# A change to a kernel

A Trainium2 kernel in Tile. Each change is traced through the code before it is run; then its result is given, and at the end why.

## The inputs

From the reference program:

~~~python
D_MODEL = 2048
BATCH = 1
SEQ = 256
DEPTH = 2
HEAD_DIM = 64
N_Q_HEADS = 16
N_KV_HEADS = 4
Q_PER_KV = N_Q_HEADS // N_KV_HEADS
ATTN_WIDTH = N_Q_HEADS * HEAD_DIM
KV_WIDTH = N_KV_HEADS * HEAD_DIM
WINDOW = 128
BLOCK = 128
ROPE_THETA = 10000.0
SGU_GROUPS = 8
SGU_GROUP_DIM = 128
SGU_WIDTH = SGU_GROUPS * SGU_GROUP_DIM
CHUNK = 128
N_BRANCHES = 2
D_FF = ((-(-8 * D_MODEL // 3) + 255) // 256) * 256
IN_WIDTH = ATTN_WIDTH + 2 * KV_WIDTH + 2 * SGU_WIDTH + N_BRANCHES * D_MODEL
EPS = 1e-6
kernel_name = "hybrid_gated_swa_sgu_block"
_drawn_inputs = setup_inputs
def setup_inputs(seed: int = 0) -> dict:
    key = jax.random.key(seed)
    ks = jax.random.split(key, 17)
    D = D_MODEL
    def nrm(k, shape, scale):
        return jax.random.normal(k, shape, jnp.float32) * scale
    return {
        "x": nrm(ks[0], (BATCH, SEQ, D), 1.0),
        "mix_norm": 1.0 + nrm(ks[1], (DEPTH, D), 0.02),
        "w_in": nrm(ks[2], (DEPTH, D, IN_WIDTH), D ** -0.5),
        "q_norm": 1.0 + nrm(ks[3], (DEPTH, HEAD_DIM), 0.02),
        "k_norm": 1.0 + nrm(ks[4], (DEPTH, HEAD_DIM), 0.02),
        "sinks": nrm(ks[5], (DEPTH, N_Q_HEADS), 0.5),
        "sgu_ln_g": 1.0 + nrm(ks[6], (DEPTH, SGU_WIDTH), 0.02),
        "sgu_ln_b": nrm(ks[7], (DEPTH, SGU_WIDTH), 0.02),
        "w_spatial": nrm(ks[8], (DEPTH, SGU_GROUPS, CHUNK, CHUNK), 0.5 * CHUNK ** -0.5),
        "b_spatial": 1.0 + nrm(ks[9], (DEPTH, SGU_GROUPS, CHUNK), 0.02),
        "w_attn_branch": nrm(ks[10], (DEPTH, ATTN_WIDTH, D), ATTN_WIDTH ** -0.5),
        "w_sgu_branch": nrm(ks[11], (DEPTH, SGU_WIDTH, D), SGU_WIDTH ** -0.5),
        "w_out": nrm(ks[12], (DEPTH, D, D), D ** -0.5),
        "ffn_norm": 1.0 + nrm(ks[13], (DEPTH, D), 0.02),
        "w_gate": nrm(ks[14], (DEPTH, D, D_FF), D ** -0.5),
        "w_up": nrm(ks[15], (DEPTH, D, D_FF), D ** -0.5),
        "w_down": nrm(ks[16], (DEPTH, D_FF, D), D_FF ** -0.5),
    }
def setup_inputs(seed=0):
    import zlib
    import numpy as np
    out = dict(_drawn_inputs(seed))
    spreads = {}
    factors = {'mix_norm': 4.044,
     'q_norm': 8.0,
     'k_norm': 8.0,
     'sinks': 197.044,
     'sgu_ln_g': 24.456,
     'sgu_ln_b': 24.146,
     'b_spatial': 5.525,
     'ffn_norm': 10.292}
    for name, (base, spread) in spreads.items():
        noise = np.random.default_rng([zlib.crc32(name.encode()), seed]).standard_normal(out[name].shape)
        drawn = base * np.exp(spread * noise) if base else spread * noise
        out[name] = __import__('jax').numpy.asarray(drawn.astype(out[name].dtype))
    for name, factor in factors.items():
        out[name] = (out[name] * factor).astype(out[name].dtype)
    return out
~~~

## The kernel

This version passes the check below. Parts that the changes do not touch are left out, as marked.

~~~python
from contextlib import ExitStack
import concourse.bass as bass
import concourse.tile as tile
from concourse import mybir
from concourse.masks import make_identity
from concourse._compat import with_exitstack
F32 = mybir.dt.float32
F32R = mybir.dt.float32r
AF = mybir.ActivationFunctionType
ALU = mybir.AluOpType
AX = mybir.AxisListType
P = 128
NT = 2
S = P * NT
D = 2048
DEPTH = 2
# ... lines 17 to 19 left out
QW = NQ * HD
KVW = NKV * HD
G = 8
SW = G * P
FF = 5632
CW = 512
# ... lines 26 to 40 stand in the diff
def hybrid_trunk(ctx: ExitStack, tc: tile.TileContext, x, mix_norm, w_in, q_norm, k_norm, sinks,
                 sgu_ln_g, sgu_ln_b, w_spatial, b_spatial, w_attn_branch, w_sgu_branch, w_out,
                 ffn_norm, w_gate, w_up, w_down, cosine, sine, out):
# ... lines 44 to 56 stand in the diff
    def nm(s):
        uid[0] += 1
        return f"{s}_{uid[0]}"
    def slot(shape, dt=F32, name="s"):
        return big.tile(shape, dt, tag="s4", name=nm(name))
    def temp(shape=(P, CW), name="t"):
# ... lines 63 to 116 stand in the diff
    stream = Stream()
    steps = []
# ... lines 119 to 126 stand in the diff
            with tc.issue_after(stream.last.ins):
                fn()
    xs = const.tile([P, NT, D], F32, name="xs")
    for c in range(NCH):
        for t in range(NT):
            nc.sync.dma_start(xs[:, t, c * CW:(c + 1) * CW],
                              x[0, t * P:(t + 1) * P, c * CW:(c + 1) * CW])
        stream.load(LOAD_BY[c])
# ... lines 135 to 141 left out
    nc.scalar.activation(table, warm[:, :1], AF.Copy)
    pw_ = ps_at.tile([P, P], F32, tag="at", name="pwarm")
    for i in range(N_WARM):
        nc.tensor.matmul(pw_, warm, warm, start=True, stop=True)
    pf = ps_at.tile([P, CW], F32, tag="at", name="pf")
    nc.tensor.transpose(pf[:, :16], first_rows, ident[:16, :16])
    first_cols = const.tile([P, 16], F32, name="first_cols")
    nc.vector.tensor_copy(first_cols, pf[:, :16])
    neg_half = const.tile([P, 24], F32, name="neg_half")
    nc.gpsimd.memset(neg_half, -0.5)
    def bcast(dst, row):
# ... lines 153 to 217 stand in the diff
            self.ss = [tiny(NCH, f"ss{t}", 2) for t in range(NT)]
            self.units = [None] * NCH
        def squares(self, c):
            for t in range(NT):
# ... lines 222 to 230 stand in the diff
                v = tiny(1, f"var{t}", 2)
                nc.vector.tensor_reduce(out=v, in_=self.ss[t], axis=AX.X, op=ALU.add)
                nc.vector.tensor_scalar(out=v, in0=v, scalar1=1.0 / D, scalar2=EPS, op0=ALU.mult, op1=ALU.add)
                r_ = tiny(1, f"rstd{t}", 2)
                rsqrt(r_, v, 1)
                rh = tiny(1, f"rhalf{t}", 2)
                nc.vector.tensor_scalar(out=rh, in0=r_, scalar1=0.5, scalar2=None, op0=ALU.mult)
                rr = tiny(1, f"rr{t}", 2)
                nc.vector.tensor_tensor(out=rr, in0=r_, in1=rh, op=ALU.mult)
                self.r.append(r_)
                self.rh.append(rh)
                self.rr.append(rr)
    norm = Norm(first_cols)
    norm.unit(0, True)
    stream.split(W_SPLIT)
    after(1, lambda: norm.unit(1, True))
    after(3, lambda: norm.unit(2, True))
    after(5, lambda: norm.unit(3, True))
    for c in range(NCH):
        after(3 + c, lambda c=c: norm.squares(c))
    after(7, lambda: norm.finish())
    mask = const.tile([P, S], F32, name="mask")
# ... lines 253 to 261 left out
    NB = DEPTH * D // P
    NV = 2 * NB + DEPTH * G
# ... lines 264 to 268 left out
    def mix_cols(l):
        return vcols[:, l * 16:(l + 1) * 16]
    def ffn_cols(l):
        return vcols[:, NB + l * 16:NB + (l + 1) * 16]
    def columns():
        pv = ps_tr.tile([P, CW], F32, tag="tr", name="pv")
        nc.tensor.transpose(pv[:, :NV], vrows, ident[:NV, :NV])
        nc.vector.tensor_copy(vcols, pv[:, :NV])
    after(11, columns)
    H2 = HD // 2
    class Layer:
        def __init__(self, l):
            self.l = l
            self.wr = [None] * 2
            self.gn = lay.tile([P, 2, HD], F32, tag="gn", name=f"gn{l}")
            bcast(self.gn[:, 0, :], q_norm[l])
# ... lines 285 to 292 stand in the diff
                self.wr[i] = wr_ = temp((P, 4, P), "wsraw")
                eng.dma_start(wr_, w_spatial[l, 4 * i:4 * i + 4].rearrange("g i j -> i g j"))
# ... lines 295 to 302 stand in the diff
        def tables(self):
            l, gn = self.l, self.gn
            self.nsnk = lay.tile([P, NQ], F32, tag="nsnk", name=f"nsnk{l}")
            nc.vector.tensor_scalar(out=self.nsnk, in0=self.snk, scalar1=-1.0, scalar2=None, op0=ALU.mult)
            nc.vector.tensor_scalar(out=gn[:, 0, :], in0=gn[:, 0, :], scalar1=HD ** -0.5, scalar2=None, op0=ALU.mult)
            self.rope = []
            for i in range(2):
                ca = lay.tile([P, NT, 2, H2], F32, tag=f"ca{i}", name=f"ca{l}_{i}")
                sa = lay.tile([P, NT, 2, H2], F32, tag=f"sa{i}", name=f"sa{l}_{i}")
                for t in range(NT):
                    for hf in range(2):
                        g_same = gn[:, i, hf * H2:(hf + 1) * H2]
                        g_other = gn[:, i, (1 - hf) * H2:(2 - hf) * H2]
                        nc.vector.tensor_tensor(out=ca[:, t, hf, :], in0=cs[:, t, :], in1=g_same, op=ALU.mult)
                        nc.vector.scalar_tensor_tensor(out=sa[:, t, hf, :], in0=sn[:, t, :],
                                                       scalar=-1.0 if hf == 0 else 1.0, in1=g_other,
# ... lines 319 to 325 stand in the diff
                    nc.tensor.transpose(pw[:, g, :], self.wr[b][:, g, :], ident)
                nc.vector.tensor_copy(self.wsT[:, 4 * b:4 * b + 4, :], pw)
    layer = [None] * DEPTH
# ... lines 329 to 339 stand in the diff
    class Attention:
        def __init__(self, pl):
            self.pl = pl
            self.qT = [None] * 2
            self.att = [None] * 2
            self.attT = [None] * 2
            self.live = {}
        def rotate(self, src, n, rope, outs):
            ca, sa = rope
            v3 = src.rearrange("p t (n d) -> p t n d", d=HD)
            sq = slot([P, NT, n, HD], name="sq")
            rq = tiny(NT * n, "rq")
            def norms():
                nc.scalar.activation(sq.rearrange("p t n d -> p t (n d)"), src, AF.Square)
                ssq = tiny(NT * n, "ssq")
                nc.vector.tensor_reduce(out=ssq, in_=sq.rearrange("p t n d -> p (t n) d"), axis=AX.X, op=ALU.add)
                nc.vector.tensor_scalar(out=ssq, in0=ssq, scalar1=1.0 / HD, scalar2=EPS, op0=ALU.mult, op1=ALU.add)
                rsqrt(rq, ssq, NT * n)
            def scaled():
                nc.vector.tensor_tensor(
                    out=v3, in0=v3, op=ALU.mult,
                    in1=rq.rearrange("p (t n) -> p t n", n=n).unsqueeze(3).to_broadcast([P, NT, n, HD]))
            def swapped():
                for hf in range(2):
                    nc.vector.tensor_tensor(
                        out=sq[:, :, :, hf * H2:(hf + 1) * H2], in0=v3[:, :, :, (1 - hf) * H2:(2 - hf) * H2],
                        in1=sa[:, :, hf, :].unsqueeze(2).to_broadcast([P, NT, n, H2]), op=ALU.mult)
            def straight():
                nc.vector.tensor_tensor(
                    out=v3, in0=v3, op=ALU.mult,
                    in1=ca.rearrange("p t a h -> p t (a h)").unsqueeze(2).to_broadcast([P, NT, n, HD]))
            def joined():
                for o in (outs or [v3]):
                    nc.vector.tensor_tensor(out=o, in0=v3, in1=sq, op=ALU.add)
            for i, step in enumerate((norms, scaled, swapped, straight, joined)):
                after(1 + i, step)
        def keys(self, kv):
            self.kv = kv
# ... lines 378 to 395 stand in the diff
            snk, nsnk = self.pl.snk, self.pl.nsnk
            pr = slot([P, 2, 2, S], name="pr")
            for j in range(2):
                pscore = ps_at.tile([P, 2, S], F32, tag="at", name=nm("psc"))
                for i in range(2):
                    pair = 2 * g + i
                    nc.tensor.matmul(pscore[:, i, :nk],
                                     self.qT[pair // 4][j * HD:(j + 1) * HD, pair % 4, t * P:(t + 1) * P],
                                     self.kT[j * HD:(j + 1) * HD, g, :nk], start=True, stop=True)
                nc.vector.tensor_tensor(out=pr[:, :, j, :nk], in0=pscore[:, :, :nk],
                                        in1=mk.unsqueeze(1).to_broadcast([P, 2, nk]), op=ALU.add)
# ... lines 407 to 410 left out
            nc.vector.scalar_tensor_tensor(out=nm_, in0=mx, scalar=-1.0, in1=nsnk[:, 4 * g:4 * g + 4],
                                           op0=ALU.mult, op1=ALU.min)
            es = tiny(4, "es")
            nc.vector.tensor_tensor(out=es, in0=nm_, in1=snk[:, 4 * g:4 * g + 4], op=ALU.add)
# ... lines 415 to 419 left out
            nc.vector.tensor_tensor(out=den, in0=den, in1=es, op=ALU.add)
            rd = tiny(4, "rd")
            nc.vector.reciprocal(out=rd, in_=den)
            after(5, lambda: self.weights(t, g, pr4, rd))
        def weights(self, t, g, pr4, rd):
            pT = []
            for kb in range(t + 1):
                pt = ps_tr.tile([P, 4, P], F32, tag="tr", name=nm("ppt"))
                for h in range(4):
                    nc.tensor.transpose(pt[:, h, :], pr4[:, h, kb * P:(kb + 1) * P], ident)
                pT_ = temp((P, 4, P), "pT")
                nc.scalar.activation(pT_, pt, AF.Copy)
                pT.append(pT_)
            after(3, lambda: self.values(t, g, pT, rd))
        def values(self, t, g, pT, rd):
            po = ps_at.tile([P, 4, HD], F32, tag="at", name=nm("po"))
            for h in range(4):
                for kb in range(t + 1):
                    nc.tensor.matmul(po[:, h, :], pT[kb][:, h, :],
                                     self.kv[:, kb, KVW + g * HD:KVW + (g + 1) * HD],
# ... lines 440 to 443 left out
    class Spatial:
        def __init__(self, pl, nrm):
            self.pl, self.nrm = pl, nrm
            self.vt, self.sguT = [None] * 2, [None] * 2
        def gelu(self, ps, dst, t):
# ... lines 449 to 455 left out
            nc.vector.scalar_tensor_tensor(out=dst[:, t, :], in0=sq, scalar=1.0, in1=xh,
                                           op0=ALU.add, op1=ALU.mult)
        def v(self, c, ps):
            self.vt[c] = vt = slot([P, NT, CW], name="v")
            for t in range(NT):
                after(1 + t, lambda t=t: self.gelu(ps, vt, t))
                after(4 + 3 * t, lambda t=t: self.center(c, t))
        def center(self, c, t):
# ... lines 464 to 471 left out
            nc.vector.tensor_scalar(out=ve, in0=mv2[:, :, 1], scalar1=EPS, scalar2=None, op0=ALU.add)
            rv = tiny(4, "rv")
            rsqrt(rv, ve, 4)
            for g in range(4):
                nc.vector.tensor_scalar(out=vt[:, t, g * P:(g + 1) * P], in0=vt[:, t, g * P:(g + 1) * P],
                                        scalar1=mv[:, 2 * g:2 * g + 1], scalar2=rv[:, g:g + 1],
                                        op0=ALU.subtract, op1=ALU.mult)
            sl = slice(c * CW, (c + 1) * CW)
            nc.vector.tensor_tensor(out=vt[:, t, :], in0=vt[:, t, :], in1=self.pl.lng[:, sl], op=ALU.mult)
            nc.vector.tensor_tensor(out=vt[:, t, :], in0=vt[:, t, :], in1=self.pl.lnb[:, sl], op=ALU.add)
        def u(self, c, ps):
            ut = slot([P, NT, CW], name="u")
            for t in range(NT):
                after(1 + t, lambda t=t: self.gelu(ps, ut, t))
            for b in range(2):
                after(12 + 3 * b, lambda b=b: self.mix(c, b, ut))
            after(20 + 16 * c, lambda: transposed(self.sguT, c, ut))
        def mix(self, c, b, ut):
            pg = ps_at.tile([P, 2, NT, P], F32, tag="at", name=nm("psg"))
            for i in range(2):
                g = 4 * c + 2 * b + i
                o = (2 * b + i) * P
                nc.tensor.matmul(pg[:, i], self.pl.wsT[:, g, :], self.vt[c][:, :, o:o + P], start=True, stop=True)
            for i in range(2):
                g = 4 * c + 2 * b + i
                o = (2 * b + i) * P
                u = ut[:, :, o:o + P]
# ... lines 499 to 590 stand in the diff
def kernel(**inputs):
    import numpy as _np
    import concourse.bacc as _bacc
    import concourse.tile as _tile
    from concourse import mybir as _mybir
# ... lines 596 to 598 left out
    def give(name, a):
        arrays[f"in_{name}_dram"] = a
        args.append(nc.dram_tensor(f"in_{name}_dram", a.shape, _mybir.dt.from_np(a.dtype), kind="ExternalInput").ap())
    for name in _INS:
        give(name, _np.ascontiguousarray(inputs[name]))
    pos = _np.arange(S, dtype=_np.float32)
# ... lines 605 to 608 left out
    for i, (shape, dtype) in enumerate(_OUTS):
        dt = _mybir.dt.from_np(_np.dtype(dtype))
        args.append(nc.dram_tensor(f"out_{i}_dram", shape, dt, kind="ExternalOutput").ap())
# ... lines 612 to 615 left out
~~~

## The check

Each version is built for the chip and then run in the instruction-level simulator with its race detector on. The run must end, and the outputs must be finite and agree with the reference within bounds. A version can fail by a data race, a semaphore race, a deadlock, NaN or inf, wrong values, a read of memory that it has not written, or a refusal by the build. The simulator fills memory that was never written with NaN and refuses most reads of bytes that still belong to an earlier tile. Tile gives a tile its slot at its first write; tiles of one tag take their slots in the order in which the code first writes them, while other ready work may be reordered; a deadlock over slots is found when the kernel is built.

## Change 1, to the kernel above

~~~diff
--- before.py
+++ after.py
@@ -26,15 +26,19 @@
 NCH = D // CW
 EPS = 1e-6
 B = 32
-W_LOAD = 5
-W_SPLIT = 3
+CW2 = 2 * CW
+W_LOAD = 4
+W_SPLIT = 5
 N_WARM = 8
-TT = 1
+N_BIG = 23
+G_WAIT = 8
 K_TURN = 7
 Q_TURN = 7
-Q_FIRST = 12
-Q_STEP = 5
-LOAD_BY = (1, 3, 4, 4)
+Q_FIRST = 19
+Q_STEP = 4
+LOAD_BY = (1, 1, 2, 2)
+ROUNDS = ((0, 1, 2, 3), (4, 5, 6, 7), (8, 9, 10))
+M_OUT, M_FFN, M_DOWN = 1, 1, 1
 GELU_A = 0.044715
 GELU_C = 0.7978845608028654
 @with_exitstack
@@ -44,13 +48,13 @@
     nc = tc.nc
     const = ctx.enter_context(tc.tile_pool(name="const", bufs=1))
     lay = ctx.enter_context(tc.tile_pool(name="lay", bufs=1))
-    big = ctx.enter_context(tc.tile_pool(name="big", bufs=29))
-    wraw = ctx.enter_context(tc.tile_pool(name="wraw", bufs=4))
-    wsp = ctx.enter_context(tc.tile_pool(name="wsp", bufs=3))
-    tmp = ctx.enter_context(tc.tile_pool(name="tmp", bufs=5))
-    turned = ctx.enter_context(tc.tile_pool(name="turned", bufs=TT))
+    big = ctx.enter_context(tc.tile_pool(name="big", bufs=N_BIG))
+    wraw = ctx.enter_context(tc.tile_pool(name="wraw", bufs=W_LOAD))
+    wsp = ctx.enter_context(tc.tile_pool(name="wsp", bufs=W_SPLIT))
+    tmp = ctx.enter_context(tc.tile_pool(name="tmp", bufs=4))
+    turned = ctx.enter_context(tc.tile_pool(name="turned", bufs=1))
     small = ctx.enter_context(tc.tile_pool(name="small", bufs=4))
-    ps_acc = ctx.enter_context(tc.tile_pool(name="ps_acc", bufs=4, space=bass.MemoryType.PSUM))
+    ps_acc = ctx.enter_context(tc.tile_pool(name="ps_acc", bufs=1, space=bass.MemoryType.PSUM))
     ps_tr = ctx.enter_context(tc.tile_pool(name="ps_tr", bufs=2, space=bass.MemoryType.PSUM))
     ps_at = ctx.enter_context(tc.tile_pool(name="ps_at", bufs=2, space=bass.MemoryType.PSUM))
     uid = [0]
@@ -63,54 +67,113 @@
         return tmp.tile(list(shape), F32, tag="t2", name=nm(name))
     def tiny(n, name, bufs=None):
         return small.tile([P, n], F32, tag=f"{name}{n}", name=nm(name), bufs=bufs)
-    def cols_of(w_ap, n):
-        return [w_ap[:, j * CW:(j + 1) * CW] for j in range(n)]
     O_KV, O_U, O_V, O_GATE = QW, QW + 2 * KVW, QW + 2 * KVW + SW, QW + 2 * KVW + 2 * SW
     NF = FF // CW
-    chunks = []
+    PRODUCTS = ("11", "t1", "t2", "22", "t3", "21", "t4")
+    class Job:
+        def __init__(self, cols, units=None, m=0):
+            self.cols = cols
+            self.wide = cols[0].shape[1] == CW2
+            self.pair = self.wide or len(cols) == 2
+            self.units = units if units is not None else list(range(cols[0].shape[0] // CW))
+            self.m = m
+            self.steps = []
+    jobs, loads, parts = [], [], []
+    def load_of(job, u, h=None):
+        ks = slice(u * CW, (u + 1) * CW) if h is None else slice(u * CW + h * 2 * P, u * CW + (h + 1) * 2 * P)
+        loads.append((job, [c[ks, :].rearrange("(k p) n -> p k n", p=P) for c in job.cols]))
+        return len(loads) - 1
+    def add_job(cols, units=None, m=0):
+        job = Job(cols, units, m)
+        jobs.append(job)
+        held = {}
+        for u in job.units[:m]:
+            held[u] = load_of(job, u, 0), load_of(job, u, 1)
+        for i, name in enumerate(PRODUCTS if m else ()):
+            for n, u in enumerate(job.units[:m]):
+                a, b = held[u]
+                v = {"11": (a, 0), "12": (a, 1), "21": (b, 0), "22": (b, 1)}
+                src, total = {"11": ("11", None), "22": ("22", None), "21": ("21", None),
+                              "t1": ("11", ("12", "11")), "t2": ("11", ("22", "11")),
+                              "t3": ("12", ("22", "12")), "t4": ("11", ("21", "11"))}[name]
+                parts.append((v[src], total and (v[total[0]], v[total[1]])))
+                job.steps.append((name, u, n == m - 1))
+        for u in job.units[m:]:
+            if not job.pair:
+                a = load_of(job, u)
+                for h in range(2):
+                    parts.append(((a, h), None))
+                    job.steps.append(("whole", u, (h, 0)))
+            else:
+                for h in range(2):
+                    a = load_of(job, u, h)
+                    for c in range(2):
+                        parts.append(((a, c), None))
+                        job.steps.append(("whole", u, (h, c)))
     for l in range(DEPTH):
         wl = w_in[l]
-        for o in (O_KV, 0, CW, O_V, O_V + CW, O_U, O_U + CW):
-            chunks.append(wl[:, o:o + CW])
-        chunks += cols_of(wl[:, O_GATE:O_GATE + D], NCH)
-        chunks += cols_of(w_attn_branch[l], NCH)
-        for j in range(NCH):
-            chunks.append(wl[:, O_GATE + D + j * CW:O_GATE + D + (j + 1) * CW])
-            chunks.append(w_sgu_branch[l, :, j * CW:(j + 1) * CW])
-        chunks += cols_of(w_out[l], NCH)
-        for f in range(NF):
-            chunks.append(w_gate[l, :, f * CW:(f + 1) * CW])
-            chunks.append(w_up[l, :, f * CW:(f + 1) * CW])
-        chunks += cols_of(w_down[l], NCH)
-    halves = [(w, h) for w in chunks for h in range(w.shape[0] // (2 * P))]
+        add_job([wl[:, O_KV:O_KV + CW]])
+        for o in (0, O_V, O_U, O_GATE, O_GATE + CW2):
+            add_job([wl[:, o:o + CW2]])
+        for o in (0, CW2):
+            add_job([w_attn_branch[l, :, o:o + CW2]])
+        for o in (0, CW2):
+            add_job([wl[:, O_GATE + D + o:O_GATE + D + o + CW2]])
+            add_job([w_sgu_branch[l, :, o:o + CW2]])
+        for o in (0, CW2):
+            add_job([w_out[l, :, o:o + CW2]], m=M_OUT)
+        for fs in ROUNDS:
+            for f in fs[::2]:
+                if f + 1 < NF:
+                    for w in (w_gate, w_up):
+                        add_job([w[l, :, f * CW:(f + 2) * CW]], m=M_FFN)
+                else:
+                    add_job([w[l, :, f * CW:(f + 1) * CW] for w in (w_gate, w_up)], m=M_FFN)
+            for o in (0, CW2):
+                add_job([w_down[l, :, o:o + CW2]], units=list(fs), m=M_DOWN)
     class Stream:
         def __init__(self):
             self.raws, self.parts = [], []
             self.at = 0
         def load(self, upto):
-            while len(self.raws) < min(upto, len(halves)):
-                w, h = halves[len(self.raws)]
-                raw = wraw.tile([P, 2, CW], F32, tag="raw", name=nm("raw"))
-                src = w[2 * h * P:2 * (h + 1) * P, :].rearrange("(k p) n -> p k n", p=P)
-                if self.raws:
-                    self.loaded = nc.sync.dma_start(raw, src)
+            while len(self.raws) < min(upto, len(loads)):
+                job, srcs = loads[len(self.raws)]
+                raw = wraw.tile([P, 2 * CW2], F32, tag="raw", name=nm("raw"))
+                if not job.pair:
+                    v = raw.rearrange("p (h k n) -> p h k n", h=2, n=CW)
+                    views = [v[:, h] for h in range(2)]
+                    for h in range(2):
+                        src = srcs[0][:, 2 * h:2 * h + 2]
+                        for k in range(2) if not self.raws else (None,):
+                            ks = slice(0, 2) if k is None else slice(k, k + 1)
+                            self.loaded = nc.sync.dma_start(views[h][:, ks], src[:, ks])
                 else:
-                    for i in range(2):
-                        self.loaded = nc.sync.dma_start(raw[:, i:i + 1], src[:, i:i + 1])
-                self.raws.append(raw)
+                    v = raw.rearrange("p (k c n) -> p k c n", c=2, n=CW)
+                    views = [v[:, :, c] for c in range(2)]
+                    if job.wide:
+                        self.loaded = nc.sync.dma_start(raw.rearrange("p (k n) -> p k n", n=CW2), srcs[0])
+                    else:
+                        for c in range(2):
+                            self.loaded = nc.sync.dma_start(views[c], srcs[c])
+                self.raws.append(views)
         def split(self, upto):
-            while len(self.parts) < min(upto, len(halves)):
-                raw = self.raws[len(self.parts)]
+            while len(self.parts) < min(upto, len(parts)):
+                (i, j), total = parts[len(self.parts)]
+                self.load(i + 1)
+                raw = self.raws[i][j]
+                if total is not None:
+                    (ia, ja), (ib, jb) = total
+                    nc.vector.tensor_tensor(out=raw, in0=self.raws[ia][ja], in1=self.raws[ib][jb], op=ALU.subtract)
                 hi = wsp.tile([P, 2, CW], F32R, tag="hi", name=nm("whi"))
                 lo = wsp.tile([P, 2, CW], F32R, tag="lo", name=nm("wlo"))
                 one = len(self.parts) < 2
-                for i in ([slice(0, 1), slice(1, 2)] if one else [slice(0, 2)]):
-                    nc.scalar.activation(hi[:, i, :], raw[:, i, :], AF.Copy)
-                    self.last = nc.vector.tensor_tensor(out=lo[:, i, :], in0=raw[:, i, :], in1=hi[:, i, :].bitcast(F32),
-                                            op=ALU.subtract)
+                for k in ([slice(0, 1), slice(1, 2)] if one else [slice(0, 2)]):
+                    nc.scalar.activation(hi[:, k, :], raw[:, k, :], AF.Copy)
+                    self.last = nc.vector.tensor_tensor(out=lo[:, k, :], in0=raw[:, k, :],
+                                                        in1=hi[:, k, :].bitcast(F32), op=ALU.subtract)
                 self.parts.append((hi, lo))
         def next(self):
-            self.load(self.at + W_LOAD)
+            self.load(parts[self.at][0][0] + W_LOAD)
             self.split(self.at + W_SPLIT)
             self.at += 1
             return self.parts[self.at - 1]
@@ -119,8 +182,8 @@
     slot_no = [0]
     def after(n, fn):
         steps.append((slot_no[0] + n, fn))
-    def tick():
-        slot_no[0] += 1
+    def tick(n=1):
+        slot_no[0] += n
         due = [s for s in steps if s[0] <= slot_no[0]]
         steps[:] = [s for s in steps if s[0] > slot_no[0]]
         for _, fn in sorted(due, key=lambda s: s[0]):
@@ -153,65 +216,156 @@
         nc.gpsimd.dma_start(dst, row.unsqueeze(0).to_broadcast([P, row.shape[0]]))
     def rsqrt(dst, src, n):
         nc.gpsimd.tensor_tensor(out=dst, in0=src, in1=neg_half[:, :n], op=ALU.pow)
-    def product(units):
-        ps = [ps_acc.tile([P, CW], F32, tag="acc", name=nm("acc")) for _ in range(NT)]
-        n = 2 * len(units)
-        for h in range(n):
+    banks = [0, 1, 2, 3]
+    job_no = [0]
+    def acc(b):
+        return ps_acc.tile([P, CW], F32, tag=f"acc{b}", name=nm("acc"))
+    def three(ps, a, b, hi, lo, first, last):
+        nc.tensor.matmul(ps, a, hi, start=first, stop=False, skip_group_check=True)
+        nc.tensor.matmul(ps, a, lo, start=False, stop=False, skip_group_check=True)
+        nc.tensor.matmul(ps, b, hi, start=False, stop=last, skip_group_check=True)
+    def run(units, done):
+        job = jobs[job_no[0]]
+        job_no[0] += 1
+        own = [acc(b) for b in (banks if job.pair else banks[:2])]
+        if job.m:
+            a, e, x, y = own
+            ps = [[x, y], [e, a]]
+            banks[:] = [banks[2], banks[3], banks[1], banks[0]]
+            into = {"11": a, "t1": e, "t2": a, "22": e, "t3": a, "21": x, "t4": y}
+            begun = {id(x), id(y)}
+            held = {}
+        elif job.pair:
+            ps = [own[:2], own[2:]]
+            begun = set()
+        else:
+            ps = [own]
+            banks[:] = banks[2:] + banks[:2]
+            begun = set()
+        left = [sum(1 for s in job.steps if s[0] == "whole" and s[2][1] == c) for c in range(len(ps))]
+        def kept(name, src):
+            held[name] = temp(name=name)
+            nc.scalar.activation(held[name], src, AF.Copy)
+        for n, (name, u, at) in enumerate(job.steps):
             hi, lo = stream.next()
-            uh, ul = units[h // 2]
+            unit = units[u]
+            if name != "whole":
+                p = into[name]
+                for k in range(2):
+                    ah, al = unit.block(name, k)
+                    three(p, ah, al, hi[:, k, :], lo[:, k, :], id(p) not in begun, at and k == 1)
+                    begun.add(id(p))
+                if at:
+                    with tc.high_priority():
+                        if name == "11":
+                            nc.scalar.activation(x, a, AF.Copy)
+                        elif name == "t1":
+                            kept("p5", e)
+                        elif name == "t2":
+                            kept("u2", a)
+                        elif name == "22":
+                            nc.vector.tensor_tensor(out=e, in0=e, in1=held["u2"], op=ALU.add)
+                        elif name == "t3":
+                            nc.scalar.activation(y, a, AF.Copy)
+                            nc.vector.tensor_tensor(out=a, in0=a, in1=held["p5"], op=ALU.add)
+                if n < len(job.steps) - 1:
+                    tick(0.5)
+                continue
+            h, c = at
+            left[c] -= 1
             for t in range(NT):
+                p = ps[c][t]
                 for kk in range(2):
-                    k = 2 * (h % 2) + kk
-                    a, b = uh[:, k, t * P:(t + 1) * P], ul[:, k, t * P:(t + 1) * P]
-                    first = h == 0 and kk == 0
-                    last = h == n - 1 and kk == 1
-                    nc.tensor.matmul(ps[t], a, hi[:, kk, :], start=first, stop=False)
-                    nc.tensor.matmul(ps[t], a, lo[:, kk, :], start=False, stop=False)
-                    nc.tensor.matmul(ps[t], b, hi[:, kk, :], start=False, stop=last)
-            if h < n - 1:
-                tick()
-        return ps
-    def turn(dst, src):
-        iv = src.rearrange("p t (k j c) -> p t k j c", j=4, c=B)
-        ov = dst.rearrange("p k (t i c) -> p t k i c", t=NT, c=B)
-        def blocks(j):
-            for i in range(4):
-                nc.vector.transpose(ov[j * B:(j + 1) * B, :, :, i, :], iv[i * B:(i + 1) * B, :, :, j, :])
-        blocks(0)
-        for j in range(1, 4):
-            after(j, lambda j=j: blocks(j))
-    def transposed(units, c, src, scale=None, cols=None, on_pe=False):
-        uh = slot([P, 4, S], F32R, "uh")
-        ul = slot([P, 4, S], F32R, "ul")
-        def parts(k0, n, src_t):
+                    k = 2 * h + kk
+                    three(p, unit.hi[:, k, t * P:(t + 1) * P], unit.lo[:, k, t * P:(t + 1) * P], hi[:, kk, :], lo[:, kk, :],
+                          id(p) not in begun, left[c] == 0 and kk == 1)
+                    begun.add(id(p))
+            if left[c] == 0:
+                done(c, ps[c])
+            tick()
+    class Unit:
+        def __init__(self, sums):
+            self.hi = slot([P, 4, S], F32R, "uh")
+            self.lo = slot([P, 4, S], F32R, "ul")
+            if sums:
+                self.shi = slot([P, 4, 2, P], F32R, "sh")
+                self.slo = slot([P, 4, 2, P], F32R, "sl")
+        def block(self, name, k):
+            if name in ("11", "21", "t4"):
+                kk, t = {"11": (k, 0), "21": (2 + k, 0), "t4": (2 + k, 1)}[name]
+                return tuple(w[:, kk, t * P:(t + 1) * P] for w in (self.hi, self.lo))
+            i = {"t1": 0, "t2": 1, "t3": 2, "22": 3}[name]
+            return self.shi[:, i, k, :], self.slo[:, i, k, :]
+    def flat(v):
+        return v.rearrange("p a b -> p (a b)") if len(v.shape) == 3 else v.rearrange("p a b c -> p (a b c)")
+    def gathered(dst, src):
+        blk = turned.tile([P, NT, CW], F32, tag="blk", name=nm("blk"))
+        for t in range(NT):
+            nc.vector.transpose(blk[:, t, :], src[:, t, :])
+        iv = blk.rearrange("p t (k j c) -> p j k t c", j=4, c=B)
+        ov = dst.rearrange("p k (t i c) -> p i k t c", t=NT, c=B)
+        for i in range(4):
+            for j in range(4):
+                nc.gpsimd.dma_start(ov[j * B:(j + 1) * B, i], iv[i * B:(i + 1) * B, j])
+    def transposed(units, c, src, scale=None, cols=None, on_pe=False, sums=False):
+        unit = Unit(sums)
+        def scaled(k):
+            return (scale or 1.0) if cols is None else cols[:, k:k + 1]
+        def plain(k0, n, src_t):
             step = n if cols is None else 1
             for k in range(0, n, step):
-                g = (scale or 1.0) if cols is None else cols[:, k0 + k:k0 + k + 1]
-                nc.scalar.activation(uh[:, k0 + k:k0 + k + step, :], src_t[:, k:k + step, :], AF.Copy, scale=g)
+                nc.scalar.activation(unit.hi[:, k0 + k:k0 + k + step, :], src_t[:, k:k + step, :], AF.Copy,
+                                     scale=scaled(k0 + k))
             for k in range(0, n, step):
-                g = (scale or 1.0) if cols is None else cols[:, k0 + k:k0 + k + 1]
                 kk = slice(k0 + k, k0 + k + step)
                 nc.vector.scalar_tensor_tensor(
-                    out=ul[:, kk, :].rearrange("p k s -> p (k s)"),
-                    in0=src_t[:, k:k + step, :].rearrange("p k s -> p (k s)"), scalar=g,
-                    in1=uh[:, kk, :].bitcast(F32).rearrange("p k s -> p (k s)"), op0=ALU.mult, op1=ALU.subtract)
+                    out=flat(unit.lo[:, kk, :]), in0=flat(src_t[:, k:k + step, :]), scalar=scaled(k0 + k),
+                    in1=flat(unit.hi[:, kk, :].bitcast(F32)), op0=ALU.mult, op1=ALU.subtract)
+        def two(hi, lo, full):
+            nc.scalar.activation(hi, full, AF.Copy)
+            nc.vector.tensor_tensor(out=flat(lo), in0=flat(full), in1=flat(hi.bitcast(F32)), op=ALU.subtract)
+        def combined(f):
+            s4 = turned.tile([P, 4, 2, P], F32, tag="blk", name=nm("s4"))
+            a11, a12, a21, a22 = (f[:, 2 * h:2 * h + 2, t * P:(t + 1) * P] for t in range(2) for h in range(2))
+            for i, (p, q, op) in enumerate(((a21, a22, ALU.add), (s4[:, 0], a11, ALU.subtract),
+                                            (a11, a21, ALU.subtract), (a12, s4[:, 1], ALU.subtract))):
+                nc.vector.tensor_tensor(out=s4[:, i], in0=p, in1=q, op=op)
+            two(unit.hi, unit.lo, f)
+            two(unit.shi, unit.slo, s4)
+            units[c] = unit
         if on_pe:
+            f = turned.tile([P, 4, S], F32, tag="tt", name=nm("tt")) if sums else None
             for b in range(2):
                 pt = ps_tr.tile([P, 2, S], F32, tag="tr", name=nm("pt"))
                 for kk in range(2):
                     k = 2 * b + kk
                     for t in range(NT):
                         nc.tensor.transpose(pt[:, kk, t * P:(t + 1) * P], src[:, t, k * P:(k + 1) * P], ident)
-                parts(2 * b, 2, pt)
-            units[c] = (uh, ul)
+                if sums:
+                    step = 2 if cols is None else 1
+                    for k in range(0, 2, step):
+                        nc.scalar.activation(f[:, 2 * b + k:2 * b + k + step, :], pt[:, k:k + step, :], AF.Copy,
+                                             scale=scaled(2 * b + k))
+                else:
+                    plain(2 * b, 2, pt)
+            if sums:
+                combined(f)
+            units[c] = unit
             return
         tt = turned.tile([P, 4, S], F32, tag="tt", name=nm("tt"))
         def done():
-            parts(2, 2, tt[:, 2:4])
-            units[c] = (uh, ul)
-        turn(tt, src)
-        after(4, lambda: parts(0, 2, tt))
-        after(5, done)
+            if sums:
+                if cols is not None or scale is not None:
+                    for k in range(4) if cols is not None else (None,):
+                        kk = slice(0, 4) if k is None else slice(k, k + 1)
+                        nc.scalar.activation(tt[:, kk], tt[:, kk], AF.Copy, scale=scaled(k))
+                combined(tt)
+            else:
+                plain(0, 2, tt[:, 0:2])
+                plain(2, 2, tt[:, 2:4])
+            units[c] = unit
+        gathered(tt, src)
+        after(G_WAIT, done)
     class Norm:
         def __init__(self, cols):
             self.cols = cols
@@ -222,9 +376,9 @@
                 junk = temp(name="junk")
                 nc.scalar.activation(junk, xs[:, t, c * CW:(c + 1) * CW], AF.Square,
                                      accum_out=self.ss[t][:, c:c + 1])
-        def unit(self, c, on_pe=False):
+        def unit(self, c, on_pe=False, sums=False):
             transposed(self.units, c, xs[:, :, c * CW:(c + 1) * CW], cols=self.cols[:, 4 * c:4 * c + 4],
-                       on_pe=on_pe)
+                       on_pe=on_pe, sums=sums)
         def finish(self):
             self.r, self.rh, self.rr = [], [], []
             for t in range(NT):
@@ -285,8 +439,6 @@
             bcast(self.gn[:, 1, :], k_norm[l])
             self.snk = lay.tile([P, NQ], F32, tag="snk", name=f"snk{l}")
             bcast(self.snk, sinks[l])
-            self.lng = lay.tile([P, SW], F32, tag="lng", name=f"lng{l}")
-            self.lnb = lay.tile([P, SW], F32, tag="lnb", name=f"lnb{l}")
         def fetch(self, i, eng):
             l = self.l
             if i < 2:
@@ -295,8 +447,13 @@
                 nc.gpsimd.affine_select(wr_, wr_, pattern=[[0, 4], [-1, P]], base=0, channel_multiplier=1,
                                         compare_op=ALU.is_ge, fill=0.0)
             else:
-                dst, row = ((self.lng, sgu_ln_g), (self.lnb, sgu_ln_b))[i - 2]
+                dst = slot([P, SW], name="ln")
+                row = (sgu_ln_g, sgu_ln_b)[i - 2]
                 eng.dma_start(dst, row[l].unsqueeze(0).to_broadcast([P, SW]))
+                if i == 2:
+                    self.lng = dst
+                else:
+                    self.lnb = dst
         def fetch_behind(self, i):
             with tc.issue_after(stream.loaded.ins):
                 self.fetch(i, nc.sync)
@@ -319,7 +476,7 @@
                                                        op0=ALU.mult, op1=ALU.mult)
                 self.rope.append((ca, sa))
         def spatial(self):
-            self.wsT = lay.tile([P, G, P], F32, tag="wsT", name=f"wsT{self.l}")
+            self.wsT = slot([P, G, P], name="wsT")
             for b in range(2):
                 pw = ps_tr.tile([P, 4, P], F32, tag="tr", name=nm("pw"))
                 for g in range(4):
@@ -329,11 +486,7 @@
     def prepare(l):
         layer[l] = pl = Layer(l)
         after(6, pl.tables)
-        if l:
-            for i in range(4):
-                pl.fetch(i, nc.gpsimd)
-            after(13, pl.spatial)
-            return
+    def parameters(pl):
         for n, i in ((13, 2), (17, 3), (21, 0), (25, 1)):
             after(n, lambda i=i: pl.fetch_behind(i))
         after(34, pl.spatial)
@@ -378,18 +531,18 @@
             kd = slot([P, NT, NKV, 2, HD], name="kd")
             self.rotate(kv[:, :, :KVW], NKV, self.pl.rope[1], [kd[:, :, :, j, :] for j in range(2)])
             self.kT = slot([P, NKV, S], name="kT")
-            after(K_TURN, lambda: turn(self.kT, kd.rearrange("p t n a d -> p t (n a d)")))
+            after(K_TURN, lambda: gathered(self.kT, kd.rearrange("p t n a d -> p t (n a d)")))
         def queries(self, c, q):
             self.rotate(q, NQ // 2, self.pl.rope[0], None)
             self.qT[c] = slot([P, 4, S], name="qT")
             self.att[c] = slot([P, NT, CW], name="att")
-            after(Q_TURN, lambda: turn(self.qT[c], q))
-            n = Q_FIRST + (4 * Q_STEP - 8) * c
+            after(Q_TURN, lambda: gathered(self.qT[c], q))
+            n = Q_FIRST + 4 * Q_STEP * c
             for t in range(NT):
                 for g in (2 * c, 2 * c + 1):
                     after(n, lambda t=t, g=g: self.scores(t, g))
                     n += Q_STEP
-            after(n + 6, lambda: transposed(self.attT, c, self.att[c]))
+            after(n + 6, lambda: transposed(self.attT, c, self.att[c], on_pe=c == 1))
         def scores(self, t, g):
             nk = P * (t + 1)
             mk = mask[:, P:] if t == 0 else mask
@@ -499,92 +652,104 @@
                 bc = 2 * NB + G * self.pl.l + g
                 nc.vector.scalar_tensor_tensor(out=u, in0=pg[:, i], scalar=vcols[:, bc:bc + 1], in1=u,
                                                op0=ALU.add, op1=ALU.mult)
-    def gate(units):
-        ps = product(units)
-        dst = slot([P, NT, CW], name="gate")
-        for t in range(NT):
-            nc.scalar.activation(dst[:, t, :], ps[t], AF.Tanh, scale=norm.rh[t])
-        tick()
-        return dst
-    def residual(units, cols):
-        nxt = Norm(cols) if cols is not None else None
-        for j in range(NCH):
-            ps = product(units)
-            for t in range(NT):
-                n = 1 if cols is not None or j < NCH - 1 else 2
-                w = CW // n
-                for i in range(n):
-                    sl = slice(j * CW + i * w, j * CW + (i + 1) * w)
-                    nc.vector.tensor_tensor(out=xs[:, t, sl], in0=ps[t][:, i * w:(i + 1) * w], in1=xs[:, t, sl],
-                                            op=ALU.add)
-                    if cols is None:
-                        eng = nc.sync if i == 0 else nc.scalar
-                        eng.dma_start(out[0, t * P:(t + 1) * P, sl], xs[:, t, sl])
-            if cols is not None:
-                after(2, lambda j=j: nxt.unit(j, j == NCH - 1))
-                after(3, lambda j=j: nxt.squares(j))
-                if j == NCH - 1:
-                    after(4, lambda: nxt.finish())
-            tick()
-        return nxt
+    def residual(units, nxt, sums, out_at=None):
+        for j in range(0, NCH, 2):
+            def done(c, ps, j=j):
+                o = j + c
+                for t in range(NT):
+                    n = 2 if out_at is not None and o == NCH - 1 else 1
+                    w = CW // n
+                    for i in range(n):
+                        sl = slice(o * CW + i * w, o * CW + (i + 1) * w)
+                        nc.vector.tensor_tensor(out=xs[:, t, sl], in0=ps[t][:, i * w:(i + 1) * w], in1=xs[:, t, sl],
+                                                op=ALU.add)
+                        if out_at is not None:
+                            eng = nc.sync if i == 0 else nc.scalar
+                            eng.dma_start(out_at[0, t * P:(t + 1) * P, sl], xs[:, t, sl])
+                if nxt is not None:
+                    after(2, lambda: nxt.unit(o, on_pe=j == 2, sums=sums and o == 0))
+                    after(3, lambda: nxt.squares(o))
+                    if o == NCH - 1:
+                        after(4, lambda: nxt.finish())
+            run(units, done)
     prepare(0)
     for l in range(DEPTH):
+        pl = layer[l]
+        parameters(pl)
         kv = slot([P, NT, CW], name="kv")
         qs = [slot([P, NT, CW], name="q") for _ in range(2)]
-        att = spa = None
-        for dst in [kv] + qs:
-            ps = product(norm.units)
-            if att is None:
-                att, spa = Attention(layer[l]), Spatial(layer[l], norm)
+        att, spa = Attention(pl), Spatial(pl, norm)
+        def scaled_into(dst, ps):
             for t in range(NT):
                 nc.vector.tensor_scalar(out=dst[:, t, :], in0=ps[t], scalar1=norm.r[t], scalar2=None, op0=ALU.mult)
-            if dst is kv:
-                att.keys(kv)
+        def kv_done(c, ps):
+            scaled_into(kv, ps)
+            att.keys(kv)
+        def q_done(c, ps):
+            scaled_into(qs[c], ps)
+            att.queries(c, qs[c])
+        run(norm.units, kv_done)
+        run(norm.units, q_done)
+        run(norm.units, spa.v)
+        run(norm.units, spa.u)
+        ga, gb, mT = [None] * NCH, [None] * NCH, [None] * NCH
+        def gate(dst, j):
+            def done(c, ps):
+                dst[j + c] = slot([P, NT, CW], name="gate")
+                for t in range(NT):
+                    nc.scalar.activation(dst[j + c][:, t, :], ps[t], AF.Tanh, scale=norm.rh[t])
+            run(norm.units, done)
+        def branch(dst, j, units, then=None):
+            def done(c, ps):
+                d = dst[j + c]
+                for t in range(NT):
+                    nc.vector.scalar_tensor_tensor(out=d[:, t, :], in0=d[:, t, :], scalar=1.0, in1=ps[t],
+                                                   op0=ALU.add, op1=ALU.mult)
+                    if then is not None:
+                        then(j + c, t)
+                if then is not None:
+                    after(2, lambda: transposed(mT, j + c, ga[j + c], scale=0.5, on_pe=j == 2,
+                                                sums=M_OUT and j + c == 0))
+            run(units, done)
+        def merge(j, t):
+            nc.vector.tensor_tensor(out=ga[j][:, t, :], in0=ga[j][:, t, :], in1=gb[j][:, t, :], op=ALU.add)
+        for j in (0, 2):
+            gate(ga, j)
+        for j in (0, 2):
+            branch(ga, j, att.attT)
+        for j in (0, 2):
+            gate(gb, j)
+            branch(gb, j, spa.sguT, merge)
+        norm = Norm(ffn_cols(l))
+        residual(mT, norm, M_FFN)
+        nxt = Norm(mix_cols(l + 1)) if l + 1 < DEPTH else None
+        for i, fs in enumerate(ROUNDS):
+            hid, hT = {}, {}
+            def gate_done(f, ps):
+                hid[f] = a = slot([P, NT, CW], name="hid")
+                for t in range(NT):
+                    th = a[:, t, :]
+                    nc.scalar.activation(th, ps[t], AF.Tanh, scale=norm.rh[t])
+                    nc.vector.scalar_tensor_tensor(out=th, in0=th, scalar=1.0, in1=ps[t], op0=ALU.add, op1=ALU.mult)
+            def up_done(f, ps):
+                a = hid[f]
+                for t in range(NT):
+                    nc.vector.scalar_tensor_tensor(out=a[:, t, :], in0=ps[t], scalar=norm.rr[t], in1=a[:, t, :],
+                                                   op0=ALU.mult, op1=ALU.mult)
+                after(2, lambda: transposed(hT, f, a, on_pe=f in fs[-2:], sums=f in fs[:M_DOWN]))
+            for f in fs[::2]:
+                if f + 1 < NF:
+                    run(norm.units, lambda c, ps: gate_done(f + c, ps))
+                    run(norm.units, lambda c, ps: up_done(f + c, ps))
+                else:
+                    run(norm.units, lambda c, ps: (gate_done, up_done)[c](f, ps))
+            if i == len(ROUNDS) - 1:
+                if nxt is not None:
+                    prepare(l + 1)
+                residual(hT, nxt, False, out if nxt is None else None)
             else:
-                att.queries(0 if dst is qs[0] else 1, dst)
-            tick()
-        for c in range(2):
-            spa.v(c, product(norm.units))
-            tick()
-        for c in range(2):
-            spa.u(c, product(norm.units))
-            tick()
-        ga = [gate(norm.units) for _ in range(NCH)]
-        for j in range(NCH):
-            ps = product(att.attT)
-            for t in range(NT):
-                nc.vector.scalar_tensor_tensor(out=ga[j][:, t, :], in0=ga[j][:, t, :], scalar=1.0, in1=ps[t],
-                                               op0=ALU.add, op1=ALU.mult)
-            tick()
-        mT = [None] * NCH
-        for j in range(NCH):
-            gb = gate(norm.units)
-            ps = product(spa.sguT)
-            for t in range(NT):
-                nc.vector.scalar_tensor_tensor(out=gb[:, t, :], in0=gb[:, t, :], scalar=1.0, in1=ps[t],
-                                               op0=ALU.add, op1=ALU.mult)
-                nc.vector.tensor_tensor(out=ga[j][:, t, :], in0=ga[j][:, t, :], in1=gb[:, t, :], op=ALU.add)
-            after(2, lambda j=j: transposed(mT, j, ga[j], scale=0.5, on_pe=j == NCH - 1))
-            tick()
-        norm = residual(mT, ffn_cols(l))
-        if l + 1 < DEPTH:
-            after(20, lambda: prepare(l + 1))
-        hT = [None] * NF
-        for f in range(NF):
-            ps = product(norm.units)
-            a = slot([P, NT, CW], name="hid")
-            for t in range(NT):
-                th = a[:, t, :]
-                nc.scalar.activation(th, ps[t], AF.Tanh, scale=norm.rh[t])
-                nc.vector.scalar_tensor_tensor(out=th, in0=th, scalar=1.0, in1=ps[t], op0=ALU.add, op1=ALU.mult)
-            tick()
-            ps = product(norm.units)
-            for t in range(NT):
-                nc.vector.scalar_tensor_tensor(out=a[:, t, :], in0=ps[t], scalar=norm.rr[t], in1=a[:, t, :],
-                                               op0=ALU.mult, op1=ALU.mult)
-            after(2, lambda f=f, a=a: transposed(hT, f, a))
-            tick()
-        norm = residual(hT, mix_cols(l + 1) if l + 1 < DEPTH else None)
+                residual(hT, None, False)
+        norm = nxt
 _INS = ['x', 'mix_norm', 'w_in', 'q_norm', 'k_norm', 'sinks', 'sgu_ln_g', 'sgu_ln_b', 'w_spatial', 'b_spatial',
         'w_attn_branch', 'w_sgu_branch', 'w_out', 'ffn_norm', 'w_gate', 'w_up', 'w_down']
 _OUTS = [((1, S, D), 'float32')]
~~~

### Trace

1. Hunks in order.
 - Constants: W_LOAD 4, W_SPLIT 5, N_BIG 23, G_WAIT 8, ROUNDS, M_* = 1.
 - Pools: `big` 23, `wraw` 4, `wsp` 5, `tmp` 4, `turned` bufs=1; `ps_acc` bufs=1 with four tags `acc0..acc3`.
 - Weight schedule: jobs, loads and parts, with seven products for a unit below `m`; `Stream` writes differences back into raw tiles.
 - `tick(n)` takes halves.
 - `run` replaces `product`; PSUM banks rotate through `banks`.
 - `Unit` adds `shi`/`slo`; `gathered` (tag `blk`) replaces `turn`; `combined` adds `s4`, also tag `blk`; `tt` keeps tag `tt`.
 - `Norm.unit` gets `sums`; lng, lnb and wsT move to tag `s4`; fetches move to `parameters`.
 - Attention turns by `gathered`; the residual, gates, branches and FFN rounds are rewritten.

2. PSUM space: `acc0..3` take 4 banks, `ps_tr` 2, `ps_at` 2, which makes 8 of 8. It fits.

3. Is the seven-product algebra right? `combined` gives S1=a21+a22, S2=S1-a11, S3=a11-a21, S4=a12-S2. Weights: T1=B12-B11, T2=B22-T1, T3=B22-B12, and t4 is B21-T2.
 - "11" puts P1 in a, copied to x. "t1" gives P5 in e, kept. "t2" adds to a, kept as u2. "22" adds S4·B22 to e, then u2: e=C12.
 - "t3" adds to a; y takes a copy; adding p5 makes a=C22. "21" makes x=C11; "t4" makes y=C21.
 - `ps = [[x, y], [e, a]]` matches column halves by token tiles.

4. x and y are seeded by ScalarE, then matmuls run with start=False. The Trainium skill's PSUM page says such writes leave the written bits alone and that a matmul adds where the bit is set. All four acc banks were earlier filled over 512 columns and 128 partitions by the q, v, u and gate jobs, so the bits are set and the seeds are added to.

5. Can raw a be replaced while t3 or t4 still needs it? The raw sequence is a,a,a,b,a,b,a. At the fourth step, raw b, `self.load(parts[self.at][0][0] + W_LOAD)` loads raw a+4, which needs a slot that a or b has to free. One step earlier `self.split(self.at + W_SPLIT)` reached seven parts, so t4 was already split in code order. With `wsp`, part at+4 takes the buffers of part at-1, whose matmuls were already issued. Both rings close.

6. Slots of `s4`, with a tick T per whole step. The kv run ends at T=8, q at 24, v at 40, u at 56, the ga gates at 88, the attention branches at 104, the gb pair at 128, and the second pair at 152. At T=143 the live tiles are 8 norm tiles, 2 ga, 4 sguT, 4+2 mT and 2 gb, 22 of 23. At FFN round 0, 10 norm tiles plus at most 10 hT plus a hid give about 21. The printed lines show no overflow; the lines of `gelu` and `center` that are left out could add short-lived tiles, which is not guessed.

7. Are units set before they are used? attT[0]: `queries` at T=22, turned at 63, set at 71. attT[1] is on PE at 80. Branches begin at 88. sguT[1] starts at 91 and is set at 99, before 120. In the last round the second down job has 3.5+8 ticks, and its following user starts after the 2+8 ticks of unit 0. The late-bound `fs` and `hT` are read two ticks later in the same round. This holds.

8. Next, `turned`, where each tag has one slot. In `branch(gb, 0, spa.sguT, merge)` there are 2 units, 8 steps, T=120 to 128. `done(0)` comes at T=126, `done(1)` at T=127. Each defers by `after(2, lambda: transposed(mT, ...))`, so mT[0] (sums true, since `M_OUT and j + c == 0`) is gathered at T=128 and mT[1] at T=129. `on_pe=j == 2` is false for both.

9. T=128, mT[0]: `tt = turned.tile(..., tag="tt")` is tt0. `gathered` writes blk0 with `nc.vector.transpose(blk[:, t, :], src[:, t, :])`, then 16 DMAs `nc.gpsimd.dma_start(ov[...], iv[...])` fill tt0. blk0 is then free. `after(G_WAIT, done)` puts the reader of tt0 at T=136.

10. T=129, mT[1]: blk1 takes the `blk` slot once blk0's DMAs finish. Its 16 DMAs are the first writes of tt1, tag `tt`. The sole `tt` slot belongs to tt0 until its last reader, so these DMAs wait. blk1 stays held, because the DMAs that read it have not run.

11. T=136, `done` for mT[0]: with scale 0.5, `nc.scalar.activation(tt[:, kk], tt[:, kk], ...)` works in place, then `combined(tt)` runs `s4 = turned.tile([P, 4, 2, P], F32, tag="blk", ...)`. The first write of s4 is `nc.vector.tensor_tensor(out=s4[:, i], in0=p, in1=q, op=op)`, and it reads tt0. It needs the `blk` slot, which blk1 holds.

12. Does anything break the ring? s4 waits for blk1's release; blk1 waits for its DMAs into tt1; tt1 waits for tt0's release; tt0 is released only after the subtractions that write s4, and `two(unit.hi, unit.lo, f)`. Reordering could help only if s4 were written before blk1, but tiles of one tag are first written in code order, and blk1 precedes s4 by seven ticks. `turned` is opened with `bufs=1` and no `bufs=` override is given on either tile. Both are 4 KiB tiles of the same tag, so they do share the slot. The ring is closed on every schedule.

13. Does an earlier pair meet this? attT[0] and the first sguT go through `plain`, which takes no `blk` tile: tt is freed without it. `kT` and `qT` turns hold `blk` only during their own DMAs, into `s4` tiles. So mT[0]/mT[1] of layer 0 is the first pair. The ffn norm's unit(0, sums) and unit(1), one tick apart, and hT[0]/hT[1] repeat the ring.

14. Remaining operands: the transposes write SBUF from VectorE, GpSimd touches only SBUF, and PSUM adds have one PSUM input (`e` with `held["u2"]`). Nothing there is met sooner.

15. Weighing: the arithmetic, rings of weights and PSUM seeds hold. The single fault is the circular wait over the one-slot tags `blk` and `tt`, certain and independent of timing. It should be found while the kernel is built, as a deadlock over slots, before any value is computed.

Verdict before the run: it deadlocks (chance of passing: 4 in 100).

### Result

The version deadlocked.

~~~text
DeadlockException: Deadlock detected!
Tile tt_605_3343 (needed by I-3347, InstDMACopy from kernel.py::309) is waiting for a slot of tag 'tt' of pool 'turned' (bufs=1); all of that tag's slots are held by tt_594_3299.
Tile s4_624_3482 (needed by I-3483, InstTensorTensor from kernel.py::332) is waiting for a slot of tag 'blk' of pool 'turned' (bufs=1); all of that tag's slots are held by blk_606_3344.
Tile acc_647_3637 (needed by I-3647, InstMatmult from kernel.py::224) is waiting for a slot of tag 'acc2' of pool 'ps_acc' (bufs=1); all of that tag's slots are held by acc_596_3319.
Tile raw_666_3744 (needed by I-3745, InstDMACopy from kernel.py::154) is waiting for a slot of tag 'raw' of pool 'wraw' (bufs=4); all of that tag's slots are held by raw_640_3597, raw_651_3641, raw_656_3675, raw_661_3709.
Tile whi_654_3659 (needed by I-3661, InstActivation from kernel.py::171) is waiting for a slot of tag 'hi' of pool 'wsp' (bufs=5); all of that tag's slots are held by whi_636_3565, whi_638_3581, whi_641_3599, whi_644_3618, whi_652_3643.
If the tiles on a line above must be live at the same time, raise bufs= for their tag or give some of them another tag.
  line 777, in kernel: with _tile.TileContext(nc, schedule_with_timeline_sim=True) as tc, tc.manual_schedule(engines={_mybir.EngineType.PE}):
~~~

## Trying a fix

Step 12 found this ring: `tt_605` waits for `tt_594`, and `s4_624` waits for `blk_606`, whose DMAs fill `tt_605`. The `acc2`, `raw` and `hi` lines are stalls behind it. Tag `t2` already has four 2 KiB slots, so two half tiles there take `s4` off `blk`.

~~~diff
--- before.py
+++ after.py
@@ -326,11 +326,13 @@
             nc.vector.tensor_tensor(out=flat(lo), in0=flat(full), in1=flat(hi.bitcast(F32)), op=ALU.subtract)
         def combined(f):
-            s4 = turned.tile([P, 4, 2, P], F32, tag="blk", name=nm("s4"))
+            sa, sb = (temp((P, 2, 2, P), "s4") for _ in range(2))
+            s = (sa[:, 0], sa[:, 1], sb[:, 0], sb[:, 1])
             a11, a12, a21, a22 = (f[:, 2 * h:2 * h + 2, t * P:(t + 1) * P] for t in range(2) for h in range(2))
-            for i, (p, q, op) in enumerate(((a21, a22, ALU.add), (s4[:, 0], a11, ALU.subtract),
-                                            (a11, a21, ALU.subtract), (a12, s4[:, 1], ALU.subtract))):
-                nc.vector.tensor_tensor(out=s4[:, i], in0=p, in1=q, op=op)
+            for i, (p, q, op) in enumerate(((a21, a22, ALU.add), (s[0], a11, ALU.subtract),
+                                            (a11, a21, ALU.subtract), (a12, s[1], ALU.subtract))):
+                nc.vector.tensor_tensor(out=s[i], in0=p, in1=q, op=op)
             two(unit.hi, unit.lo, f)
-            two(unit.shi, unit.slo, s4)
+            two(unit.shi[:, 0:2], unit.slo[:, 0:2], sa)
+            two(unit.shi[:, 2:4], unit.slo[:, 2:4], sb)
             units[c] = unit
         if on_pe:
~~~

With the sums in tag `t2`, the readers of the first `tt` tile need no `blk` slot, so that tile is freed and the second gather can go on. The pools grow by nothing. Two sums beside `p5` and `u2` make four tiles for four slots, and `junk` tiles pass through quickly. The main risk is a later fault that the build never reached, such as the 23 slots of `s4` in the FFN rounds or a value error. Chance of passing: 70 in 100.

The patched version was refused by the build.

~~~text
ValueError: Unable to balance aps with more than 3 dims for APs kT_74_464 and blk_96_587 with shapes [32, 8, 1, 32] and [32, 4, 2, 32]; aps [[1024, 32], [128, 8], [1, 1], [1, 32]] and [[1024, 32], [128, 4], [512, 2], [1, 32]]
  Generated at kernel.py:309
  line 779, in kernel: with _tile.TileContext(nc, schedule_with_timeline_sim=True) as tc, tc.manual_schedule(engines={_mybir.EngineType.PE}):
~~~

### A second try, on top of the first

The ring over `tt` and `blk` is gone: no deadlock is reported, and a second fault that it hid now shows. Line 309 is the DMA in `gathered`, here from `blk_96` to `kT_74`. Each copy has partition, `k`, `t` and `c`. In the destination `k` steps 256 and `t` 128, so they merge into 8 runs of step 128. In `blk` `k` steps 128 and `t` 512, which cannot merge. Four dims of `[32, 4, 2, 32]` remain and more than 3 are refused. The change brought this with `gathered`; all its callers share the line. A copy has to have three dims. One per `t` gives `[32, 4, 32]` on both sides, names the same bytes and leaves the transposes alone. The printed weight loads have three dims at most.

~~~diff
--- before.py
+++ after.py
@@ -307,5 +307,6 @@
         for i in range(4):
             for j in range(4):
-                nc.gpsimd.dma_start(ov[j * B:(j + 1) * B, i], iv[i * B:(i + 1) * B, j])
+                for t in range(NT):
+                    nc.gpsimd.dma_start(ov[j * B:(j + 1) * B, i, :, t], iv[i * B:(i + 1) * B, j, :, t])
     def transposed(units, c, src, scale=None, cols=None, on_pe=False, sums=False):
         unit = Unit(sums)
~~~

Every copy of `gathered` now has 32 partitions, 4 runs and 32 contiguous elements on both sides, so nothing is left to balance beyond three dims. A gather issues 32 DMAs instead of 16, into disjoint bytes, and takes no further slot. The schedule shifts, but code order does not. What remains open is the values and the race detector, which no run has reached; the algebra, the block mapping and the PSUM seeds recount correctly. Chance of passing: 77 in 100.

The patched version passed the check.

The patch cures both faults for the check and keeps the seven-product jobs, the staging tile and the order; the patched version was not run on a chip. It gives up the single split of all four sums, shares the four `t2` slots with `p5`, `u2` and `junk`, and doubles the DMAs of a gather. The first try's count of `t2` left out the `pT` and `wsraw` tiles, which also come from `temp`, and any such tile in the lines left out; that four slots suffice is shown by the passing build, not by that count. A tag of its own in `turned` for `s4`, 4 KiB more, would also open the ring. That was not run, so whether it fits and passes is open; the first patch alone was refused by the build.

## Why change 1 failed

A tile of a one-slot tag waits for its slot until the earlier tile of that tag is released, and tiles of one tag are first written in code order; the stated check gives the second half, the message shows the first. Before the change `turn` wrote `tt` from VectorE, so no staging tile stood between `src` and `tt`, and the reader of `tt` wrote nothing into `turned`.

The second rule comes from the second message: a DMA whose two access patterns, once made to match in shape, still have more than 3 dims is refused by the build. A pair of dims that merges on one side only still counts on the other. The earlier kernel did not meet this, because `turn` moved the blocks with `nc.vector.transpose` and without a DMA.

On a chip. The build stops while the instructions are being ordered, so no program exists and nothing reaches a chip.

The trace in hindsight. Steps 8 to 12 decided the first result: they hold, and name the four tiles of the ring (tt0, tt1, blk1 and s4) and both waits.

Step 15 calls the ring "The single fault", which the second run contradicts. Steps 9 and 10 count 16 DMAs for a gather without counting the dims of one copy, and step 14 checks engines and PSUM inputs but not access patterns. The first run could not show this, because it stopped at the deadlock.

The choice in step 13 of the mT pair as the first is supported by the `acc2` tag of acc_596, but the message does not state it. The slot count of step 6 leaves out any tiles in unprinted lines; the patched version was built, so no deadlock over the 23 slots remains. The algebra and PSUM seeds of steps 3 and 4 were not run in the failing version; the patched version ran them and its outputs agreed with the reference.

To carry over. When a staging tile shares a one-slot tag with a tile that a later step of the same chain writes, lay two consecutive chains side by side. Check whether the second chain's staging tile can hold the slot while it waits for a buffer that only the first chain's later step releases. With more slots in the tags, lay as many more chains side by side. For any DMA, also count the dims after merging, on both sides: two dims that merge on one side only still count.
